# Even-layer round schedule: projection tiles 3, 4 and 5 spread differently among the RWKV steps of the previous round, with the gate of tile 3 taken earlier on ACT and DVE

A Trainium2 kernel in raw Bass, reviewed for correctness before it was run.

## The reference

~~~python
import jax, jax.numpy as jnp
from jax import lax
import numpy as np
D_MODEL = 1024
BATCH = 1
SEQ = 512
DEPTH = 2
P_DIM = 256
N_EVEN = (DEPTH + 1) // 2
N_ODD = DEPTH // 2
EPS = 1e-6
A_HEADS = 8
A_HEAD_DIM = 128
A_WIDTH = A_HEADS * A_HEAD_DIM
A_CHUNK = 64
B_HEADS = 16
B_HEAD_DIM = 64
B_WIDTH = B_HEADS * B_HEAD_DIM
B_RANK_W = 64
B_RANK_A = 64
B_LN_EPS = 64e-5
RW_SLAB = 3 * B_WIDTH + B_RANK_W + B_RANK_A
EV_WIDTH = A_WIDTH + B_WIDTH
EV_IN = 3 * A_WIDTH + RW_SLAB + EV_WIDTH
C_HEADS = 8
C_HEAD_DIM = 64
C_WIDTH = C_HEADS * C_HEAD_DIM
C_BLOCK = 256
C_TOPK = 3
C_QCHUNK = 16
D_BLOCKS = 8
D_BLOCK_DIM = 128
D_WIDTH = D_BLOCKS * D_BLOCK_DIM
D_CONV = 4
LRU_C = 8.0
OD_WIDTH = C_WIDTH + D_WIDTH
OD_IN = 3 * C_WIDTH + D_WIDTH + OD_WIDTH
kernel_name = 'hybrid_hgrn2_rwkv7_moba_rglru_trunk'
def _rmsnorm(x, g):
    xf = x.astype(jnp.float32)
    y = xf * lax.rsqrt(jnp.mean(jnp.square(xf), axis=-1, keepdims=True) + EPS)
    return (y * g.astype(jnp.float32)).astype(x.dtype)
def _shift(z):
    return jnp.pad(z, ((0, 0), (1, 0), (0, 0)))[:, :-1]
def _hgrn2(q, f_logit, i, lb):
    bsz, seq, _ = q.shape
    log_f = jnp.logaddexp(jnp.log(lb), jnp.log1p(-lb) + jax.nn.log_sigmoid(f_logit))
    k = -jnp.expm1(log_f)
    q = jax.nn.silu(q)
    nc = seq // A_CHUNK
    def chunks(z):
        return z.reshape(bsz, nc, A_CHUNK, A_HEADS, A_HEAD_DIM).transpose(1, 0, 3, 2, 4)
    causal = jnp.tril(jnp.ones((A_CHUNK, A_CHUNK), dtype=bool))
    def step(state, inp):
        qc, gc, kc, vc = inp
        G = jnp.cumsum(gc, axis=2)
        diff = jnp.where(causal[:, :, None], G[:, :, :, None, :] - G[:, :, None, :, :], -jnp.inf)
        attn = jnp.einsum('bhtk,bhsk,bhtsk->bhts', qc, kc, jnp.exp(diff))
        o = jnp.einsum('bhts,bhsv->bhtv', attn, vc) + jnp.einsum('bhtk,bhkv->bhtv', qc * jnp.exp(G), state)
        g_last = G[:, :, -1:, :]
        state = jnp.exp(g_last[:, :, 0, :, None]) * state + jnp.einsum('bhsk,bhsv->bhkv', kc * jnp.exp(g_last - G), vc)
        return state, o
    s0 = jnp.zeros((bsz, A_HEADS, A_HEAD_DIM, A_HEAD_DIM), q.dtype)
    _, o = lax.scan(step, s0, (chunks(q), chunks(log_f), chunks(k), chunks(i)))
    return o.transpose(1, 0, 3, 2, 4).reshape(bsz, seq, A_HEADS, A_HEAD_DIM)
def _rwkv7(r, k, v, w_lr, a_lr, w0, w2, a0, a2, k_k, k_a, r_k, ln_g, ln_b):
    bsz, seq, _ = r.shape
    hs = (B_HEADS, B_HEAD_DIM)
    heads = lambda z: z.reshape(bsz, seq, B_HEADS, B_HEAD_DIM)
    w = -jax.nn.softplus(-(w0 + jnp.tanh(w_lr) @ w2)) - 0.5
    decay = jnp.exp(-jnp.exp(w))
    a = jax.nn.sigmoid(a0 + a_lr @ a2)
    r, k, v, a, decay = heads(r), heads(k), heads(v), heads(a), heads(decay)
    kk = k * k_k.reshape(hs)
    kk = kk / jnp.maximum(jnp.linalg.norm(kk, axis=-1, keepdims=True), 1e-12)
    k = k * (1.0 + (a - 1.0) * k_a.reshape(hs))
    def step(state, inp):
        rt, wt, kt, vt, kkt, at = inp
        sa = jnp.einsum('bhvk,bhk->bhv', state, -kkt)
        state = state * wt[:, :, None, :] + sa[..., None] * (kkt * at)[:, :, None, :] + vt[..., None] * kt[:, :, None, :]
        return state, jnp.einsum('bhvk,bhk->bhv', state, rt)
    tm = lambda z: jnp.moveaxis(z, 1, 0)
    s0 = jnp.zeros((bsz, B_HEADS, B_HEAD_DIM, B_HEAD_DIM), r.dtype)
    _, y = lax.scan(step, s0, (tm(r), tm(decay), tm(k), tm(v), tm(kk), tm(a)))
    y = jnp.moveaxis(y, 0, 1)
    mu = jnp.mean(y, axis=-1, keepdims=True)
    var = jnp.mean(jnp.square(y - mu), axis=-1, keepdims=True)
    y = (y - mu) * lax.rsqrt(var + B_LN_EPS) * ln_g.reshape(hs) + ln_b.reshape(hs)
    y = y + jnp.sum(r * k * r_k.reshape(hs), axis=-1, keepdims=True) * v
    return y.reshape(bsz, seq, B_WIDTH)
def _moba(q, k, v):
    bsz, seq, _ = q.shape
    nb = -(-seq // C_BLOCK)
    sp = nb * C_BLOCK
    nq = sp // C_QCHUNK
    topk = min(C_TOPK, nb)
    scale = C_HEAD_DIM ** -0.5
    def heads(z):
        z = jnp.pad(z, ((0, 0), (0, sp - seq), (0, 0)))
        return z.reshape(bsz, sp, C_HEADS, C_HEAD_DIM).transpose(0, 2, 1, 3)
    qh, kh, vh = heads(q), heads(k), heads(v)
    kb = kh.reshape(bsz, C_HEADS, nb, C_BLOCK, C_HEAD_DIM)
    vb = vh.reshape(bsz, C_HEADS, nb, C_BLOCK, C_HEAD_DIM)
    qblk = jnp.arange(sp) // C_BLOCK
    gate = jnp.einsum('bhtd,bhnd->bhtn', qh, jnp.mean(kb, axis=3)).astype(jnp.float32)
    gate = jnp.where(jnp.arange(nb)[None, :] < qblk[:, None], gate, -jnp.inf)
    _, idx = lax.top_k(gate, topk)
    valid = idx < qblk[:, None]
    to_chunks = lambda z: jnp.moveaxis(z.reshape(bsz, C_HEADS, nq, C_QCHUNK, z.shape[-1]), 2, 0)
    bi = jnp.arange(bsz)[:, None, None, None]
    hi = jnp.arange(C_HEADS)[None, :, None, None]
    key_off = jnp.arange(C_BLOCK)
    q_off = jnp.arange(C_QCHUNK)
    def attend(args):
        qc, ic, vc_, start = args
        k_sel = kb[bi, hi, ic]
        v_sel = vb[bi, hi, ic]
        blk = start // C_BLOCK
        k_own = lax.dynamic_index_in_dim(kb, blk, axis=2, keepdims=False)
        v_own = lax.dynamic_index_in_dim(vb, blk, axis=2, keepdims=False)
        s_sel = jnp.einsum('bhqd,bhqjkd->bhqjk', qc, k_sel).astype(jnp.float32) * scale
        s_sel = jnp.where(vc_[..., None], s_sel, -jnp.inf).reshape(bsz, C_HEADS, C_QCHUNK, topk * C_BLOCK)
        s_own = jnp.einsum('bhqd,bhkd->bhqk', qc, k_own).astype(jnp.float32) * scale
        causal = (blk * C_BLOCK + key_off)[None, :] <= (start + q_off)[:, None]
        s_own = jnp.where(causal, s_own, -jnp.inf)
        prob = jax.nn.softmax(jnp.concatenate([s_sel, s_own], axis=-1), axis=-1).astype(v.dtype)
        p_sel = prob[..., :topk * C_BLOCK].reshape(bsz, C_HEADS, C_QCHUNK, topk, C_BLOCK)
        p_own = prob[..., topk * C_BLOCK:]
        return jnp.einsum('bhqjk,bhqjkd->bhqd', p_sel, v_sel) + jnp.einsum('bhqk,bhkd->bhqd', p_own, v_own)
    starts = jnp.arange(nq, dtype=jnp.int32) * C_QCHUNK
    o = lax.map(attend, (to_chunks(qh), to_chunks(idx), to_chunks(valid), starts))
    o = o.transpose(1, 2, 0, 3, 4).reshape(bsz, C_HEADS, sp, C_HEAD_DIM)[:, :, :seq]
    return o.transpose(0, 2, 1, 3).reshape(bsz, seq, C_WIDTH)
def _rglru(xr, conv_w, conv_b, wa, ba, wx, bx, lam):
    bsz, seq, _ = xr.shape
    xf = xr.astype(jnp.float32)
    xc = lax.conv_general_dilated(xf, conv_w.astype(jnp.float32)[:, None, :], window_strides=(1,),
                                  padding=[(D_CONV - 1, 0)], dimension_numbers=('NWC', 'WIO', 'NWC'),
                                  feature_group_count=D_WIDTH) + conv_b
    blocks = xc.reshape(bsz, seq, D_BLOCKS, D_BLOCK_DIM)
    r = jax.nn.sigmoid(jnp.einsum('bsnd,nde->bsne', blocks, wa).reshape(bsz, seq, D_WIDTH) + ba)
    i = jax.nn.sigmoid(jnp.einsum('bsnd,nde->bsne', blocks, wx).reshape(bsz, seq, D_WIDTH) + bx)
    log_a = -LRU_C * r * jax.nn.softplus(-lam)
    a = jnp.exp(log_a)
    b = jnp.sqrt(-jnp.expm1(2.0 * log_a)) * (i * xc)
    def combine(lhs, rhs):
        return lhs[0] * rhs[0], rhs[0] * lhs[1] + rhs[1]
    _, h = lax.associative_scan(combine, (a, b), axis=1)
    return h
def _even_layer(x, norm_g, w_in, w_out, lb, hg_norm, mu, w0, w2, a0, a2, k_k, k_a, r_k, ln_g, ln_b):
    bsz, seq, _ = x.shape
    h = _rmsnorm(x, norm_g)
    z = (h @ w_in).astype(jnp.float32)
    za, zb, gate = jnp.split(z, [3 * A_WIDTH, 3 * A_WIDTH + RW_SLAB], axis=-1)
    qa, fa, ia = jnp.split(za, 3, axis=-1)
    zb = zb + (_shift(zb) - zb) * mu
    rb, kb, vb, wlr, alr = jnp.split(zb, [B_WIDTH, 2 * B_WIDTH, 3 * B_WIDTH, 3 * B_WIDTH + B_RANK_W], axis=-1)
    oa = _rmsnorm(_hgrn2(qa, fa, ia, lb), hg_norm.reshape(A_HEADS, A_HEAD_DIM)).reshape(bsz, seq, A_WIDTH)
    ob = _rwkv7(rb, kb, vb, wlr, alr, w0, w2, a0, a2, k_k, k_a, r_k, ln_g, ln_b)
    y = jnp.concatenate([oa, ob], axis=-1) * jax.nn.silu(gate)
    return y.astype(x.dtype) @ w_out
def _odd_layer(x, norm_g, w_in, w_out, conv_w, conv_b, wa, ba, wx, bx, lam):
    h = _rmsnorm(x, norm_g)
    z = h @ w_in
    qc, kc, vc, xd, gate = jnp.split(z, [C_WIDTH, 2 * C_WIDTH, 3 * C_WIDTH, 3 * C_WIDTH + D_WIDTH], axis=-1)
    oc = _moba(qc, kc, vc).astype(jnp.float32)
    od = _rglru(xd, conv_w, conv_b, wa, ba, wx, bx, lam)
    y = jnp.concatenate([oc, od], axis=-1) * jax.nn.silu(gate.astype(jnp.float32))
    return y.astype(x.dtype) @ w_out
def setup_inputs(seed: int = 0) -> dict:
    key = jax.random.key(seed)
    ks = iter(jax.random.split(key, 40))
    nrm = lambda shape, scale: scale * jax.random.normal(next(ks), shape, jnp.float32)
    gain = lambda shape: 1.0 + 0.1 * jax.random.normal(next(ks), shape, jnp.float32)
    uni = lambda shape, lo, hi: jax.random.uniform(next(ks), shape, jnp.float32, lo, hi)
    a8 = uni((N_ODD, D_WIDTH), 0.9, 0.999)
    sig = a8 ** (1.0 / LRU_C)
    lam = jnp.log(sig) - jnp.log1p(-sig)
    return {
        'x': nrm((BATCH, SEQ, D_MODEL), 1.0),
        'p': nrm((DEPTH, BATCH, SEQ, P_DIM), 1.0),
        'ev_norm': gain((N_EVEN, D_MODEL)),
        'ev_w_in': nrm((N_EVEN, D_MODEL, EV_IN), D_MODEL ** -0.5),
        'ev_w_out': nrm((N_EVEN, EV_WIDTH, D_MODEL), EV_WIDTH ** -0.5),
        'hg_lb_logits': 1.0 + nrm((N_EVEN, A_WIDTH), 0.5),
        'hg_norm': gain((N_EVEN, A_WIDTH)),
        'rw_mu': uni((N_EVEN, RW_SLAB), 0.0, 1.0),
        'rw_w0': uni((N_EVEN, B_WIDTH), -6.5, -1.5),
        'rw_w2': nrm((N_EVEN, B_RANK_W, B_WIDTH), 0.5 * B_RANK_W ** -0.5),
        'rw_a0': nrm((N_EVEN, B_WIDTH), 0.1),
        'rw_a2': nrm((N_EVEN, B_RANK_A, B_WIDTH), B_RANK_A ** -0.5),
        'rw_k_k': 0.85 + nrm((N_EVEN, B_WIDTH), 0.05),
        'rw_k_a': 1.0 + nrm((N_EVEN, B_WIDTH), 0.05),
        'rw_r_k': nrm((N_EVEN, B_WIDTH), 0.1),
        'rw_ln_g': gain((N_EVEN, B_WIDTH)),
        'rw_ln_b': nrm((N_EVEN, B_WIDTH), 0.01),
        'od_norm': gain((N_ODD, D_MODEL)),
        'od_w_in': nrm((N_ODD, D_MODEL, OD_IN), D_MODEL ** -0.5),
        'od_w_out': nrm((N_ODD, OD_WIDTH, D_MODEL), OD_WIDTH ** -0.5),
        'lru_conv_w': nrm((N_ODD, D_CONV, D_WIDTH), D_CONV ** -0.5),
        'lru_conv_b': nrm((N_ODD, D_WIDTH), 0.01),
        'lru_wa': nrm((N_ODD, D_BLOCKS, D_BLOCK_DIM, D_BLOCK_DIM), D_BLOCK_DIM ** -0.5),
        'lru_ba': nrm((N_ODD, D_WIDTH), 0.01),
        'lru_wx': nrm((N_ODD, D_BLOCKS, D_BLOCK_DIM, D_BLOCK_DIM), D_BLOCK_DIM ** -0.5),
        'lru_bx': nrm((N_ODD, D_WIDTH), 0.01),
        'lru_lambda': lam,
        'ple_proj': nrm((DEPTH, P_DIM, D_MODEL), P_DIM ** -0.5),
        'ple_gate': nrm((DEPTH, D_MODEL, D_MODEL), D_MODEL ** -0.5),
        'ple_norm': gain((DEPTH, D_MODEL)),
        'final_norm': gain((D_MODEL,)),
    }
def reference(x, p, ev_norm, ev_w_in, ev_w_out, hg_lb_logits, hg_norm, rw_mu, rw_w0, rw_w2, rw_a0, rw_a2,
              rw_k_k, rw_k_a, rw_r_k, rw_ln_g, rw_ln_b, od_norm, od_w_in, od_w_out, lru_conv_w, lru_conv_b,
              lru_wa, lru_ba, lru_wx, lru_bx, lru_lambda, ple_proj, ple_gate, ple_norm, final_norm):
    s = jax.nn.softmax(hg_lb_logits.astype(jnp.float32), axis=0)
    lower_bounds = jnp.maximum(jnp.cumsum(s, axis=0) - s[0], 0.0)
    for i in range(DEPTH):
        j = i // 2
        if i % 2 == 0:
            x = x + _even_layer(x, ev_norm[j], ev_w_in[j], ev_w_out[j], lower_bounds[j], hg_norm[j], rw_mu[j],
                                rw_w0[j], rw_w2[j], rw_a0[j], rw_a2[j], rw_k_k[j], rw_k_a[j], rw_r_k[j],
                                rw_ln_g[j], rw_ln_b[j])
        else:
            x = x + _odd_layer(x, od_norm[j], od_w_in[j], od_w_out[j], lru_conv_w[j], lru_conv_b[j],
                               lru_wa[j], lru_ba[j], lru_wx[j], lru_bx[j], lru_lambda[j])
        x = x + (p[i] @ ple_proj[i]) * jax.nn.sigmoid(_rmsnorm(x, ple_norm[i]) @ ple_gate[i])
    return _rmsnorm(x, final_norm)
_drawn_inputs = setup_inputs
def setup_inputs(seed=0):
    import zlib
    import numpy as np
    out = dict(_drawn_inputs(seed))
    spreads = {}
    factors = {'rw_w2': 8.0,
     'rw_a0': 4.62,
     'rw_k_k': 17.207,
     'rw_k_a': 3.231,
     'rw_ln_b': 8.0,
     'lru_conv_b': 3.638,
     'lru_ba': 64.0,
     'lru_bx': 64.0}
    for name, (base, spread) in spreads.items():
        noise = np.random.default_rng([zlib.crc32(name.encode()), seed]).standard_normal(out[name].shape)
        drawn = base * np.exp(spread * noise) if base else spread * noise
        out[name] = __import__('jax').numpy.asarray(drawn.astype(out[name].dtype))
    for name, factor in factors.items():
        out[name] = (out[name] * factor).astype(out[name].dtype)
    return out
~~~

## The kernel before

This version passed the check below.

Parts that the change does not touch are left out, as marked.

~~~python
from contextlib import ExitStack
import numpy as np
import concourse.bass as bass
from concourse import mybir
F32 = mybir.dt.float32
F32R = mybir.dt.float32r
U8 = mybir.dt.uint8
ALU = mybir.AluOpType
ACT = mybir.ActivationFunctionType
T = 512
D = 1024
P = 128
KC = D // P
CH = 4
L = T // CH
RC = 8
RL = T // RC
EPS = 1e-6
LN_EPS = 64e-5
KAPPA = float(np.exp(-0.5))
LN2 = float(np.log(2.0))
EV_ROUNDS = 8
OD_ROUNDS = 4
TILES = 8
LEVELS = 7
N_MASK = LEVELS * 2 * P + T + P + 7 * P + 2 * RL
EV_UNITS = 2 * (TILES * EV_ROUNDS + 1)
# ... lines 28 to 31 left out
U_ODD = U_PRJ1 + 4
U_OUT1 = U_ODD + 2 * TILES * OD_ROUNDS
U_GAT1 = U_OUT1 + 3 * KC
N_UNITS = U_GAT1 + 2 * KC
ODD_OUTPUTS = (0, 1, 2, 4, 5, 6, 7, 8, 9, 3, 10, 11)
SLOTS = 4
(MU_K, MU_R, MU_V, W0, A0, K_K, K_A, R_K, LN_G, LN_B, LB_LOGIT, HG_G,
 OMU_K, OMU_R, OMU_V, LB, OLB) = range(17)
N_EV, N_EVP = 12, 17
CW0, CW1, CW2, CW3, CONV_B, BA, BX, LAM, CNEG, CPOS = range(10)
N_OD, N_ODP = 8, 10
PER_ROUND = dict(
# ... lines 44 to 70 left out
def bank_turn(i, j):
# ... lines 72 to 75 left out
    return j // 2
def freed(i, j):
    return count(f"free{j % 2}", i, bank_turn(i, j))
def trunk(nc, xT, pT, wall, par_e, par_o, gains, w2a2, lru_w, masks, out):
    ctx = ExitStack()
    with ctx:
        def sb(name, shape, dt=F32):
            return ctx.enter_context(nc.sbuf_tensor(name, shape, dt))
        sem = {n: ctx.enter_context(nc.semaphore(n)) for n in PER_ROUND}
        raw_loaded = [ctx.enter_context(nc.semaphore(f"raw_loaded{i}")) for i in range(SLOTS)]
        x_loaded = [ctx.enter_context(nc.semaphore(f"x_loaded{i}")) for i in range(4)]
        masks_loaded = ctx.enter_context(nc.semaphore("masks_loaded"))
        x_again = ctx.enter_context(nc.semaphore("x_again"))
        const_loaded = ctx.enter_context(nc.semaphore("const_loaded"))
        w2_loaded = ctx.enter_context(nc.semaphore("w2_loaded"))
        lru_loaded = ctx.enter_context(nc.semaphore("lru_loaded"))
        p_loaded = ctx.enter_context(nc.semaphore("p_loaded"))
        stored = ctx.enter_context(nc.semaphore("stored"))
        vector_copies = ctx.enter_context(nc.semaphore("vector_copies"))
        splits = ctx.enter_context(nc.semaphore("splits"))
# ... lines 96 to 110 left out
        psum = ctx.enter_context(nc.psum_tensor("psum", [P, 8, T], F32))
# ... lines 112 to 230 left out
        def _(pool):
            def split_unit(g, slot, first=False):
                u = g * SLOTS + slot
                pool.wait_ge(raw_loaded[slot], 16 * (g + 1))
# ... lines 235 to 249 left out
        def _(pe):
# ... lines 251 to 268 left out
            def tile(r, j, unit0, free, first_free, stage=None):
                half_tile(r, j, 0, unit0, free, first_free, stage)
                half_tile(r, j, 1, unit0, free, first_free, stage)
            def part_tile(i, j, first, end, stage=None):
                o = bank[j % 2][:, :]
                turn = bank_turn(i, j)
                if first == 0:
                    if turn:
                        pe.wait_ge(sem[f"free{j % 2}"], count(f"free{j % 2}", i, turn - 1))
                    elif not (isinstance(i, int) and i == 0):
                        pe.wait_ge(sem[f"free{j % 2}"], count(f"free{j % 2}", i - 1, 3))
                for c in range(first, end):
                    u = tile_unit(i, j) + c // 4
                    slot = (u if isinstance(i, int) else 2 * j + c // 4) % SLOTS
                    if c % 4 == 0 or c == first:
                        pe.wait_ge(sem["w_ready"], u + 1)
                    if stage is not None:
# ... lines 286 to 329 left out
            def token_rows(r, n, head):
                if n == 0:
                    pe.wait_ge(sem["rw_bonus"], count("rw_bonus", r))
                    if head:
                        pe.wait_ge(sem["free1"], freed(r + 1, 1))
                    else:
                        pe.wait_ge(sem["prj_evac"], count("prj_evac", 0, 1))
                elif n == 1:
                    if head:
                        pe.wait_ge(sem["free0"], freed(r + 1, 2))
                else:
                    pe.wait_ge(sem["rw_tok"], count("rw_tok", r, n - 1))
                    if n == 2:
                        pe.wait_ge(sem["rw_ops"], count("rw_ops", r, 3))
                o = bank[1 if n == 0 else 0]
                for p in range(4):
                    at = slice(p * P, (p + 1) * P)
                    if n == 0:
                        last = mm(o[:, at], wv[:, at], centre)
                    elif n == 3:
                        g, grp = p // 2, p % 2
                        last = pe.transpose(o[:, at], ar[:, g, 2 * grp:2 * grp + 2, 0, :], ident)
# ... lines 352 to 412 left out
            def value_rows(r):
                pe.wait_ge(sem["rw_masked"], count("rw_masked", r, 4))
                pe.wait_ge(sem["rw_tok"], count("rw_tok", r, 0))
                for grp in range(2):
                    for e, q, g, p in in_group(grp):
                        last = mm(bank[2 + g][rows[q], P * grp + 64 * e:P * grp + 64 * e + 64], rw_m[rows[g], e, p, 4, :],
                                  v_tok[rows[g], e, p, :])
                last.then_inc(sem["rw_g"], 1)
            def state_sums(r, first):
                if first:
                    pe.wait_ge(sem["rw_ge"], count("rw_ge", r))
                    pe.wait_ge(sem["rw_tok"], count("rw_tok", r, 2))
                for p in range(4):
                    for g in range(2):
                        for e in range(2):
                            o = bank[2 + g][rows[e], 64 * p:64 * p + 64]
                            if first:
                                mm(o, rw_m[rows[g], e, p, 3, :], v_tok[rows[g], e, p, :], p == 0, False)
                            else:
                                last = mm(o, rw_m[rows[g], e, p, 2, :], uw[rows[g], p // 2, p % 2, e, 0, :], False, True)
                if not first:
                    last.then_inc(sem["rw_nu"], 1)
            def output_sums(r, first):
                for p in range(4):
                    for g in range(2):
                        for e in range(2):
                            o = bank[2 + g][rows[e], 256 + 64 * p:256 + 64 * p + 64]
                            if first:
                                mm(o, v_tok[rows[g], e, p, :], rw_m[rows[g], e, p, 5, :], False, False)
                            else:
                                mm(o, uw[rows[g], p // 2, p % 2, e, 0, :], rw_m[rows[g], e, p, 1, :], False, False)
            def solved_rows(r, grp):
                pe.wait_ge(sem["rw_x"], count("rw_x", r, 10 + grp))
                if grp == 0:
                    pe.wait_ge(sem["rw_tok"], count("rw_tok", r, 3))
                for e, q, g, p in in_group(grp):
                    last = mm(bank[4 + 2 * grp + q][rows[g], P * e:P * e + P], pt[rows[q], grp, g, 1, e, :],
                              ga[rows[q], g, grp, e, :, :])
                last.then_inc(sem["rw_uw"], 1)
            def transitions(r):
# ... lines 453 to 459 left out
                last.then_inc(sem["rw_mr"], 1)
            def hop(r, c):
                if c == 1:
                    pe.wait_ge(sem["rw_np"], count("rw_np", r))
# ... lines 464 to 475 left out
            def hg_values(r):
                pe.wait_ge(sem["free0"], freed(r, 4))
                pe.wait_ge(sem["hg_masked"], count("hg_masked", r, 0))
                for c in range(CH):
                    last = pe.transpose(H0[:, c * L:(c + 1) * L], hv[:, c * L:(c + 1) * L], ident)
                last.then_inc(sem["hg_vt"], 1)
            def hg_level(r, lvl):
# ... lines 483 to 486 left out
                if lvl == 2:
                    pe.wait_ge(sem["hg_vtok"], count("hg_vtok", r))
                elif lvl > 2:
                    pe.wait_ge(sem["hg_masked"], count("hg_masked", r, lvl - 2))
                keys = hk if lvl == 0 else kr[:, lvl % 4, :]
# ... lines 492 to 504 left out
                    last = mm(H1[64:P, odd], hk[:, odd], hq[:, odd])
                last.then_inc(sem["hg_qk"], 1)
            def hg_keys(r):
                pe.wait_ge(sem["hg_lvl"], count("hg_lvl", r, 7))
                pe.wait_ge(sem["hg_even"], count("hg_even", r, 13))
                pe.wait_ge(sem["hg_masked"], count("hg_masked", r, 6))
                for c in range(CH - 1):
                    last = pe.transpose(H0[:, c * L:(c + 1) * L], kr[:, 3, c * L:(c + 1) * L], ident)
                last.then_inc(sem["hg_kt"], 1)
            def hg_changes(r):
                pe.wait_ge(sem["hg_ktok"], count("hg_ktok", r))
                for c in range(CH - 1):
                    last = mm(H0[:, c * L:(c + 1) * L], h_ktok[:, c * L:(c + 1) * L], h_vtok[:, c * L:(c + 1) * L])
                last.then_inc(sem["hg_kv"], 1)
            def hg_outputs(r):
                pe.wait_ge(sem["hg_masked"], count("hg_masked", r, 7))
                for c in range(CH):
                    at = slice(c * L, (c + 1) * L)
                    mm(H1[:, at], h_vtok[:, at], attn[:, at], c == 0, c == 0)
                for c in range(1, CH):
                    at = slice(c * L, (c + 1) * L)
                    pe.wait_ge(sem["hg_state"], count("hg_state", r, c - 1))
                    last = mm(H1[:, at], h_state[:, (c - 1) * P:c * P], qp[:, 3, at], False, True)
                last.then_inc(sem["hg_o"], 1)
            def hg_norm(r):
                pe.wait_ge(sem["hg_sq"], count("hg_sq", r))
                mm(H0[:, :], ones, hk).then_inc(sem["hg_ssq"], 1)
            def even_round(i, head=True, pair=True):
                r = i - 1
                first = is_first(i)
                def t(j, start=0, end=KC):
                    if head or j == 3:
                        part_tile(i, j, start, end, 0 if first and j == 3 else None)
                def level(lvl):
                    if head:
                        hg_level(i, lvl)
                def embedding(m):
                    if not head:
                        if m == 0:
                            pe.wait_ge(sem["free0"], count("free0", EV_ROUNDS - 1, 3))
                            pe.wait_ge(sem["free1"], freed(EV_ROUNDS, 3))
                        else:
                            pe.wait_ge(sem["prj_evac"], count("prj_evac", 0, m - 1))
                        if m == 2:
                            pe.wait_ge(sem["rw_tok"], count("rw_tok", r, 3))
                        embed(0, m, U_PRJ0, (0, 1))
                if pair:
                    low_rank(r)
                if first or not head:
                    t(3)
                t(0, 0, 4)
                if pair:
                    key_norm(r)
                    hg_norm(r)
                t(0, 4, KC)
                if pair and not is_first(r):
                    head_var(r - 1)
                t(1, 0, 4)
                if pair:
                    bonus(r)
                t(1, 4, KC)
                t(2)
                embedding(0)
                embedding(1)
                if pair:
                    products(r)
                    turned_products(r)
                    token_rows(r, 0, head)
                    token_rows(r, 1, head)
                    inverse_pt(r, 1, 0)
                    inverse_pt(r, 1, 1)
                    key_products(r, 0)
                    inverse_n(r, 1, 0)
                    inverse_n(r, 1, 1)
                    key_products(r, 1)
                    for lvl in range(2, 5):
                        inverse_pt(r, lvl, 0)
                        inverse_pt(r, lvl, 1)
                        if lvl == 4:
                            value_rows(r)
                        elif head:
                            t(3, lvl - 2, lvl - 1)
                        inverse_n(r, lvl, 0)
                        inverse_n(r, lvl, 1)
                        if lvl < 4:
                            token_rows(r, lvl, head)
                        elif head:
                            t(3, 2, 3)
                    inverse_pt(r, 5, 0)
                    inverse_pt(r, 5, 1)
                    if head:
                        t(3, 3, 4)
                    inverse_last(r, 0)
                    inverse_last(r, 1)
                    state_sums(r, True)
                    output_sums(r, True)
                    solved_rows(r, 0)
                    solved_rows(r, 1)
                if head and not first:
                    t(3, 4, 6)
                embedding(2)
                if pair:
                    transitions(r)
                    output_sums(r, False)
                    state_sums(r, False)
                if head and not first:
                    t(3, 6, KC)
                embedding(3)
                for c in range(1, 5):
                    if pair:
                        hop(r, c)
                    t(4, 2 * c - 2, 2 * c)
                if pair:
                    hop(r, 5)
                t(5, 0, 2)
                if pair:
                    hop(r, 6)
                t(5, 2, 4)
                level(0)
                level(1)
                if pair:
                    state_outputs(r)
                if head:
                    hg_values(i)
                t(5, 4, KC)
                level(2)
                level(3)
                t(6)
                level(4)
                level(5)
                t(7, 0, 4)
                level(6)
                if head:
                    hg_diagonal(i)
                    hg_keys(i)
                t(7, 4, 6)
                if head:
                    hg_changes(i)
                t(7, 6, KC)
                if head:
                    hg_outputs(i)
            for i in range(EV_ROUNDS):
                even_round(i, pair=i > 0)
            even_round(EV_ROUNDS, head=False)
            head_var(EV_ROUNDS - 1)
            def out_projection(stage, unit0, n_chunks, y_from):
                ring = lambda c: (c - n_chunks) % 8
                for c in range(n_chunks - 4):
                    pe.wait_ge(sem["y_split"], count("y_split", 0, y_from + c))
                    for half in range(2):
                        if stage == 2 and c == 0 and half == 1:
                            pe.wait_ge(sem["mo_y"], count("mo_y", OD_ROUNDS - 1))
                        u = unit0 + 2 * c + half
# ... lines 658 to 672 left out
            def gate_projection(stage, unit0):
                for c in range(4):
                    pe.wait_ge(sem["h_ready"], count("h_ready", stage, c))
                    for half in range(2):
                        u = unit0 + 2 * c + half
                        pe.wait_ge(sem["w_ready"], count("w_ready", u))
                        for k in range(4):
                            n = 4 * half + k
                            if c == 0 and n < 7:
                                pe.wait_ge(sem["x_added"], count("x_added", stage - 1, n + 1))
                            elif c == 0:
                                pe.wait_ge(sem["ln_done"], count("ln_done", stage))
                            last = split_products(bank[(n + 1) % 8], u % SLOTS, k, h_split[:, c, :], h_split[:, KC + c, :],
# ... lines 686 to 719 left out
            def mo_scores(r, qt):
                w = (qt + 1) * L
                if qt:
                    pe.wait_ge(sem["mo_exp"], count("mo_exp", r, 2 * qt - 1))
                elif not (isinstance(r, int) and r == 0):
                    pe.wait_ge(sem["ru_i"], count("ru_i", r - 1, 1))
                pe.wait_ge(sem["ofree1"], count("ofree1", r, 0))
# ... lines 727 to 765 left out
            def odd_round(i):
                first = isinstance(i, int) and i == 0
                for j in range(4):
                    tile(i, j, U_ODD, "ofree", first and j < 2, 2 if first and j == 0 else None)
                ru_gates(i, 0)
                mo_scores(i, 0)
# ... lines 772 to 793 left out
        def _(act):
            def f(o, i, func, bias=0.0, scale=1.0, **kw):
                return act.activation(o, i, func, bias=bias, scale=scale, **kw)
            def tile_done(r, j, unit0=None):
                act.wait_ge(sem["units_done"], (tile_unit(r, j) if unit0 is None else r * 2 * TILES + unit0 + 2 * j) + 2)
            def is_first(r):
# ... lines 800 to 827 left out
            def output_high(unit0, n_chunks, y_from, rows, c):
                if c == 0:
                    act.wait_ge(sem["units_done"], EV_UNITS if unit0 == U_OUT0 else unit0)
                elif c == 6:
                    act.wait_ge(sem["units_done"], unit0)
                if c >= 8:
# ... lines 834 to 851 left out
            def level_copies(r, lvl):
# ... lines 853 to 856 left out
                if lvl >= 4:
                    act.wait_ge(sem["hg_qk"], count("hg_qk", r, lvl - 4))
                elif lvl == 3 and not is_first(r):
                    act.wait_ge(sem["hg_kt"], count("hg_kt", r - 1))
                keys = hk if lvl == 1 else kr[:, (lvl - 1) % 4, :]
                f(halves(qp[:, lvl % 4, :], m)[0], halves(qp[:, (lvl - 1) % 4, :], m)[0], ACT.Copy).then_inc(sem["hg_even"], 1)
                f(halves(kr[:, lvl % 4, :], m)[1], halves(keys, m)[1], ACT.Copy).then_inc(sem["hg_even"], 1)
            def shifted(i, n, j):
                tile_done(i, j)
                if n == 0:
                    act.wait_ge(sem["cur_e"], count("cur_e", i))
                    if is_first(i):
                        act.wait_ge(sem["free1"], freed(0, 3))
                    else:
                        act.wait_ge(sem["free1"], freed(i - 1, 7))
                else:
                    act.wait_ge(sem[f"free{(j - 1) % 2}"], freed(i, j - 1))
                f(shift[:, 1:T + 1], bank[j % 2][:, :], ACT.Copy, scale=cur_e[:, MU_K + n:MU_K + n + 1]).then_inc(sem["shifted"], 1)
            def token_rows(r, n):
                act.wait_ge(sem["rw_tr"], count("rw_tr", r, n))
                if n == 3:
                    f(ga.rearrange("p g r e s t -> p (g r e) s t")[:, :, 1, :], bank[0].rearrange("p (c t) -> p c t", t=64),
                      ACT.Copy).then_inc(sem["rw_tok"], 1)
                    return
                dst = (v_tok, rw_m[:, :, :, 2, :], rw_m[:, :, :, 3, :])[n]
                f(dst, bank[1 if n == 0 else 0].rearrange("p (c e t) -> p e c t", e=2, c=4), ACT.Copy).then_inc(sem["rw_tok"], 1)
            def inverse_pt(r, lvl, grp):
                act.wait_ge(sem["rw_pt"], count("rw_pt", r, 2 * (lvl - 1) + grp))
# ... lines 885 to 908 left out
            def even_round(i, head=True, pair=True):
# ... lines 910 to 914 left out
                if is_first(i):
                    tile_done(0, 3)
                    act.wait_ge(sem["zeroed"], count("zeroed", 0))
                    f(shift[:, 1:T + 1], bank[1][:, :], ACT.Copy, scale=mu_lr[:, 0:1]).then_inc(sem["lr_shift"], 1)
                    act.wait_ge(sem["free1"], freed(0, 3))
                    f(lr[0:64, :], lr[0:64, :], ACT.Tanh).then_inc(sem["lr_ready"], 1)
                if pair:
                    act.wait_ge(sem["cur_r"], count("cur_r", r))
                    act.wait_ge(sem["rw_wx"], count("rw_wx", r))
                    f(e_neg[:, :, 1:RL + 1], R0[:, :].rearrange("p (c t) -> p c t", c=RC), ACT.Sigmoid, bias=cur_r[:, W0:W0 + 1]).then_inc(sem["rw_sw"], 1)
                    act.wait_ge(sem["rw_ax"], count("rw_ax", r))
                    f(w_a, R1[:, :], ACT.Sigmoid, bias=cur_r[:, A0:A0 + 1]).then_inc(sem["rw_av"], 1)
                    if head:
                        act.dma_start(w2_slot[0:64, 0, :], w2a2[bass.ds(i, 1), 0:64, :]).then_inc(w2_loaded, 16)
# ... lines 929 to 944 left out
                if not head:
                    tile_done(i, 3)
                    act.wait_ge(sem["free1"], freed(i - 1, 3))
                    f(sig_a, bank[1][:, :], ACT.Sigmoid).then_inc(sem["sig_gb"], 1)
                    split_embedding(0, EV_UNITS)
                    embedding_tiles(0, 0, U_PRJ0, (0, 1))
                    embedding_tiles(0, 1, U_PRJ0, (0, 1))
                if head:
                    tile_done(i, 0)
                    f(sig_b, bank[0][:, :], ACT.Sigmoid).then_inc(sem["sig_q"], 1)
                if pair:
                    if is_first(r):
                        act.wait_ge(sem["zeroed"], count("zeroed", 0))
                    f(xinv.rearrange("p r (n t) -> p (r n) t", t=64), ident64.unsqueeze(1).to_broadcast([P, RC, RL]),
                      ACT.Copy).then_inc(sem["rw_reset"], 1)
                if head:
                    tile_done(i, 1)
                    if pair and not is_first(r):
                        act.wait_ge(sem["free1"], freed(i - 1, 3))
                    f(sig_a, bank[1][:, :], ACT.Sigmoid).then_inc(sem["sig_f"], 1)
                    act.wait_ge(sem["free0"], freed(i, 0))
                    f(sig_b, bank[1][:, :], ACT.Sigmoid, scale=-1.0).then_inc(sem["free1"], 1)
                    tile_done(i, 2)
                    act.wait_ge(sem["fk"], count("fk", i, 0))
                    f(sig_a, bank[0][:, :], ACT.Sigmoid).then_inc(sem["sig_ga"], 1)
                if pair:
                    token_rows(r, 0)
                    token_rows(r, 1)
                    for lvl in range(1, 6):
                        inverse_pt(r, lvl, 0)
                        inverse_pt(r, lvl, 1)
                        if lvl in (2, 3):
                            token_rows(r, lvl)
                        elif lvl == 4:
                            value_rows(r)
                    solved_rows(r)
                if not head:
                    for c in range(3):
                        high(c)
                    embedding_tiles(0, 2, U_PRJ0, (0, 1))
                if head:
                    level_copies(i, 1)
                if pair:
                    transitions(r)
                if head:
                    level_copies(i, 2)
                    if pair:
                        tile_done(i, 3)
                        act.wait_ge(sem["free0"], freed(i, 2))
                        f(sig_a, bank[1][:, :], ACT.Sigmoid).then_inc(sem["sig_gb"], 1)
                    level_copies(i, 3)
                    tile_done(i, 4)
                    if pair:
                        act.wait_ge(sem["hg_vt"], count("hg_vt", r))
                    f(hv, bank[0][:, :], ACT.Copy).then_inc(sem["free0"], 1)
                    level_copies(i, 4)
                    act.wait_ge(sem["hg_vt"], count("hg_vt", i))
                    f(h_vtok, H0[:, :], ACT.Copy).then_inc(sem["hg_vtok"], 1)
                    shifted(i, 0, 5)
                    level_copies(i, 5)
                if pair:
                    if not head:
                        for c in range(3, 6):
                            high(c)
                        embedding_tiles(0, 3, U_PRJ0, (0, 1))
                    out_squares(r)
                    if not head:
                        act.dma_start(x, xT).then_inc(x_again, 16)
                if head:
                    act.wait_ge(sem["free1"], freed(i, 5))
                    f(t1, wk, ACT.Square, scale=cur_e[:, K_K:K_K + 1]).then_inc(sem["rw_ksq"], 1)
                    level_copies(i, 6)
                    shifted(i, 1, 6)
                    level_copies(i, 7)
                    act.wait_ge(sem["hg_kt"], count("hg_kt", i))
                    f(h_ktok[:, 0:3 * L], H0[:, 0:3 * L], ACT.Copy).then_inc(sem["hg_ktok"], 1)
                    shifted(i, 2, 7)
                    act.wait_ge(sem["hg_o"], count("hg_o", i))
                    f(hk, H1[:, :], ACT.Square).then_inc(sem["hg_sq"], 1)
            even_round(0, pair=False)
            even_round(1)
            with act.Fori(2, EV_ROUNDS) as i:
                even_round(i)
# ... lines 1028 to 1039 left out
            def gates(stage, between=None):
                for n in range(KC):
                    if n == 2 and between:
                        between()
                    act.wait_ge(sem["gate_z"], count("gate_z", stage // 2, n))
                    f(sg[:, n % 2, :], sg[:, n % 2, :], ACT.Sigmoid).then_inc(sem["gate_sig"], 1)
                    if n:
                        squares(stage + 1, n - 1)
# ... lines 1048 to 1098 left out
            def odd_round(i, last=False):
# ... lines 1100 to 1103 left out
                act.dma_start(lru_slot, lru_w[i] if isinstance(i, int) else lru_w[bass.ds(i, 1), :, :, :]).then_inc(lru_loaded, 16)
                tile_done(i, 0, U_ODD)
                lru_input(i, 0)
                tile_done(i, 1, U_ODD)
                act.wait_ge(sem["conv_pad"], count("conv_pad", 0))
                f(mq, bank[1][:, :], ACT.Copy).then_inc(sem["ofree1"], 1)
                if not is_first(i):
                    lru_scales(i - 1)
                    lru_roots(i - 1)
                tile_done(i, 3, U_ODD)
                f(mv, bank[1][:, :], ACT.Copy).then_inc(sem["ofree1"], 1)
                weights(i, 0)
# ... lines 1116 to 1118 left out
                for n in range(2 * CH):
# ... lines 1120 to 1122 left out
                    if n == 0:
                        tile_done(i, 4, U_ODD)
                        lru_input(i, 1)
                for b in range(2):
                    at = 6 if b == 0 else 2
                    act.wait_ge(sem["ru_r_mm"], count("ru_r_mm", i, b))
                    f(u_r[b], bank[at][:, :], ACT.Sigmoid, bias=cur_o[:, BA, b:b + 1]).then_inc(sem["ru_r"], 1)
                    act.wait_ge(sem["ru_i_mm"], count("ru_i_mm", i, b))
                    f(u_i[b], bank[at + 1][:, :], ACT.Sigmoid, bias=cur_o[:, BX, b:b + 1]).then_inc(sem["ru_i"], 1)
                if last:
                    output_high(U_OUT1, 4 + KC, 2 * KC, ODD_OUTPUTS, 0)
# ... lines 1134 to 1136 left out
                for n, free in ((0, ("ofree1", 2)), (1, ("ofree0", 3)), (2, ("ofree1", 3))):
                    act.wait_ge(sem[free[0]], count(free[0], i, free[1]))
                    f(osig[:, n, :], og[:, n, :], ACT.Sigmoid).then_inc(sem["o_sig"], 1)
            odd_round(0)
            with act.Fori(1, OD_ROUNDS - 1) as i:
# ... lines 1142 to 1155 left out
        def _(dve):
            def is_first(r):
                return isinstance(r, int) and r == 0
            def tile_done(r, j, unit0=0):
                dve.wait_ge(sem["units_done"], r * 2 * TILES + unit0 + 2 * j + 2)
            def stt(o, a, scalar, b, op0, op1):
# ... lines 1162 to 1240 left out
            def masked_copy(dst, mask, src):
                dve.sem_inc(vector_copies, 1)
                return dve.copy_predicated(dst, mask, src)
            def gated(i, j, ready, sig, dst):
                dve.wait_ge(sem[ready], count(ready, i - 1 if j == 3 else i))
                if j == 3 and not is_first(i - 1):
                    dve.wait_ge(sem["rw_y"], count("rw_y", i - 2))
                dve.tensor_tensor(dst, bank[j % 2][:, :], sig, ALU.mult).then_inc(sem[f"free{j % 2}"], 1)
            def mixed(i, n, j, dst):
                dve.wait_ge(sem["shifted"], count("shifted", i, n))
                stt(dst, bank[j % 2][:, :], cur_e[:, OMU_K + n:OMU_K + n + 1], shift[:, 0:T], ALU.mult, ALU.add).then_inc(sem[f"free{j % 2}"], 1)
            def level(r, lvl, parts=(0, 1)):
                if lvl == 0:
                    dve.wait_ge(sem["fk"], count("fk", r, 1))
# ... lines 1255 to 1276 left out
            def masked(r, lvl):
# ... lines 1278 to 1280 left out
                if lvl == LEVELS - 1:
                    dve.tensor_copy(halves(attn[0:64], 64)[1], halves(bank[4][0:64], 64)[1]).then_inc(sem["hg_masked"], 1)
                elif lvl < LEVELS:
                    m = 1 << lvl
                    _, dst = halves(attn, m)
# ... lines 1286 to 1389 left out
            def pair_out(r, cur):
# ... lines 1391 to 1397 left out
                stt(y[:, KC + r, :] if isinstance(r, int) else y[:, bass.ds(r + KC, 1), :].rearrange("p a t -> p (a t)"),
                           y_sq, cur[:, LN_B:LN_B + 1], g_b, ALU.add, ALU.mult).then_inc(sem["rw_y"], 1)
            def even_round(i, head=True, pair=True):
                r = i - 1
# ... lines 1402 to 1426 left out
                if head:
                    gated(i, 0, "sig_q", sig_b, hq)
                if pair:
                    head_out(r)
                    if not is_first(r):
                        pair_out(r - 1, cur_t)
                    bonus(r)
                if not head:
                    split_embedding(0)
                    gated(i, 3, "sig_gb", sig_a, g_b)
                if head:
                    dve.wait_ge(sem["free1"], freed(i, 1))
                    if pair:
                        dve.wait_ge(sem["hg_y"], count("hg_y", r))
                    dve.tensor_scalar(hf, sig_a, cur_e[:, OLB:OLB + 1], cur_e[:, LB:LB + 1], ALU.mult, ALU.add).then_inc(sem["fk"], 1)
                    dve.tensor_scalar(hk, sig_b, cur_e[:, OLB:OLB + 1], None, ALU.mult).then_inc(sem["fk"], 1)
                    level(i, 0)
                    gated(i, 2, "sig_ga", sig_a, g_a)
                if pair:
                    dve.wait_ge(sem["rw_reset"], count("rw_reset", r))
                    for grp in range(2):
                        strict(r, grp)
                        inverse_start(r, grp)
                    upto(r)
                    inverse_pt(r, 1, 0)
                    inverse_pt(r, 1, 1)
                    for lvl in range(1, 5):
                        inverse_n(r, lvl, 0)
                        inverse_n(r, lvl, 1)
                        if lvl <= 2:
                            key_masks(r, lvl - 1)
                        inverse_pt(r, lvl + 1, 0)
                        inverse_pt(r, lvl + 1, 1)
                    inverse_last(r, 0)
                    inverse_last(r, 1)
                    solved_rows(r)
                def between(what, *args):
                    if head:
                        what(i, *args)
                between(level, 1)
                if pair:
                    state_sums(r)
                    hop_add(r, 1)
                    state_readers(r)
                    between(level, 2, (0,))
                    hop_state(r, 1)
                    hop_add(r, 2)
                    between(level, 2, (1,))
                    hop_state(r, 2)
                    hop_add(r, 3)
                    between(level, 3, (0,))
                    hop_state(r, 3)
                    hop_add(r, 4)
                    between(level, 3, (1,))
                    hop_state(r, 4)
                    hop_add(r, 5)
                    if head:
                        gated(i, 3, "sig_gb", sig_a, g_b)
                    hop_state(r, 5)
                    hop_add(r, 6)
                    hop_state(r, 6)
                    between(masked, 0)
                else:
                    level(i, 2)
                    level(i, 3)
                    masked(i, 0)
                if not head:
                    for c in range(4):
                        low(c)
                if head:
                    masked(i, 1)
                    level(i, 4)
                    mixed(i, 0, 5, wk)
                    level(i, 5)
                    masked(i, 2)
                    masked(i, 3)
                    level(i, 6)
                    mixed(i, 1, 6, wr)
                    masked(i, 4)
                    level(i, 7)
                    masked(i, 5)
                    masked(i, 6)
                    masked(i, 7)
                    states(i)
                    mixed(i, 2, 7, wv)
            even_round(0, pair=False)
            even_round(1)
            with dve.Fori(2, EV_ROUNDS) as i:
                even_round(i)
            even_round(EV_ROUNDS, head=False)
            pair_out(EV_ROUNDS - 1, cur_r)
# ... lines 1518 to 1591 left out
            def gate_tile(i, n, j):
                tile_done(i, j, U_ODD)
                dve.tensor_copy(og[:, n, :], bank[j % 2][:, :]).then_inc(sem[f"ofree{j % 2}"], 1)
            def gate(i, n):
# ... lines 1596 to 1613 left out
            def odd_round(i, last=False):
# ... lines 1615 to 1620 left out
                if not is_first(i):
                    lru_differences(i - 1)
                tile_done(i, 2, U_ODD)
                dve.tensor_copy(mk, bank[0][:, :]).then_inc(sem["ofree0"], 1)
                if not is_first(i):
# ... lines 1626 to 1670 left out
def kernel(**inputs):
# ... lines 1672 to 1729 left out
    for lvl in range(LEVELS):
# ... lines 1731 to 1734 left out
        m8[:, lvl * 256:(lvl + 1) * 256] = np.tile(pairs, (1, 4))
        if lvl < 6:
# ... lines 1737 to 1739 left out
            m8[:, 2432 + lvl * P:2432 + (lvl + 1) * P] = np.tile(pairs, (1, 4))
            if lvl == 5:
                pairs = (row // (2 * m) == late[None] // (2 * m)) & (row % (2 * m) < m)
                m8[:, 3200:3328] = np.tile(pairs, (1, 4))
    m8[:, 1792:2304] = np.tile(np.eye(P), (1, 4))
# ... lines 1745 to 1760 left out
    d = {n: nc.dram_tensor(n, v.shape, mybir.dt.from_np(v.dtype), kind="ExternalInput").ap() for n, v in arrays.items()}
    out = nc.dram_tensor("out", (P, KC, T), F32, kind="ExternalOutput").ap()
# ... lines 1763 to 1767 left out
~~~

## The change

The change fills TensorE's idle time in the even rounds. While the triangular inverse of pair `r` runs, PE waits on ACT and DVE copies, so single chunks of tile 3, and then the first chunks of tile 4, are placed between the inverse steps. Tile 3 now finishes inside the inverse, so its sigmoid on ACT and `gated(i, 3, ...)` on DVE move ahead of `solved_rows`, which frees bank 1 for tile 5 during the hops. HGRN2 levels 0 and 1 move up between hops 4 and 5 to cover the latency of the state chain.

~~~diff
--- before.py
+++ after.py
@@ -534,8 +534,11 @@
                 first = is_first(i)
                 def t(j, start=0, end=KC):
                     if head or j == 3:
                         part_tile(i, j, start, end, 0 if first and j == 3 else None)
+                def filler(j, start, end):
+                    if head:
+                        part_tile(i, j, start, end)
                 def level(lvl):
                     if head:
                         hg_level(i, lvl)
                 def embedding(m):
@@ -573,56 +576,65 @@
                     token_rows(r, 1, head)
                     inverse_pt(r, 1, 0)
                     inverse_pt(r, 1, 1)
                     key_products(r, 0)
+                    pe.wait_ge(sem["rw_tok"], count("rw_tok", r, 0))
+                    filler(3, 0, 1)
                     inverse_n(r, 1, 0)
                     inverse_n(r, 1, 1)
                     key_products(r, 1)
+                    filler(3, 1, 2)
                     for lvl in range(2, 5):
                         inverse_pt(r, lvl, 0)
                         inverse_pt(r, lvl, 1)
                         if lvl == 4:
                             value_rows(r)
-                        elif head:
-                            t(3, lvl - 2, lvl - 1)
+                        filler(3, 2 * lvl - 2, 2 * lvl - 1)
                         inverse_n(r, lvl, 0)
                         inverse_n(r, lvl, 1)
                         if lvl < 4:
                             token_rows(r, lvl, head)
-                        elif head:
-                            t(3, 2, 3)
+                        filler(3, 2 * lvl - 1, 2 * lvl)
                     inverse_pt(r, 5, 0)
                     inverse_pt(r, 5, 1)
-                    if head:
-                        t(3, 3, 4)
+                    filler(4, 0, 1)
                     inverse_last(r, 0)
                     inverse_last(r, 1)
+                    filler(4, 1, 2)
                     state_sums(r, True)
                     output_sums(r, True)
                     solved_rows(r, 0)
                     solved_rows(r, 1)
-                if head and not first:
-                    t(3, 4, 6)
+                else:
+                    t(4, 0, 2)
+                t(4, 2, 4)
                 embedding(2)
                 if pair:
                     transitions(r)
                     output_sums(r, False)
                     state_sums(r, False)
-                if head and not first:
-                    t(3, 6, KC)
+                t(4, 4, 6)
                 embedding(3)
-                for c in range(1, 5):
-                    if pair:
-                        hop(r, c)
-                    t(4, 2 * c - 2, 2 * c)
-                if pair:
-                    hop(r, 5)
-                t(5, 0, 2)
-                if pair:
-                    hop(r, 6)
-                t(5, 2, 4)
+                if pair:
+                    hop(r, 1)
+                t(4, 6, 7)
+                if pair:
+                    hop(r, 2)
+                t(4, 7, KC)
+                t(5, 0, 1)
+                if pair:
+                    hop(r, 3)
+                t(5, 1, 2)
+                if pair:
+                    hop(r, 4)
                 level(0)
                 level(1)
+                if pair:
+                    hop(r, 5)
+                t(5, 2, 3)
+                if pair:
+                    hop(r, 6)
+                t(5, 3, 4)
                 if pair:
                     state_outputs(r)
                 if head:
                     hg_values(i)
@@ -976,8 +988,12 @@
                         if lvl in (2, 3):
                             token_rows(r, lvl)
                         elif lvl == 4:
                             value_rows(r)
+                    if head:
+                        tile_done(i, 3)
+                        act.wait_ge(sem["free0"], freed(i, 2))
+                        f(sig_a, bank[1][:, :], ACT.Sigmoid).then_inc(sem["sig_gb"], 1)
                     solved_rows(r)
                 if not head:
                     for c in range(3):
                         high(c)
@@ -987,12 +1003,8 @@
                 if pair:
                     transitions(r)
                 if head:
                     level_copies(i, 2)
-                    if pair:
-                        tile_done(i, 3)
-                        act.wait_ge(sem["free0"], freed(i, 2))
-                        f(sig_a, bank[1][:, :], ACT.Sigmoid).then_inc(sem["sig_gb"], 1)
                     level_copies(i, 3)
                     tile_done(i, 4)
                     if pair:
                         act.wait_ge(sem["hg_vt"], count("hg_vt", r))
@@ -1458,8 +1470,10 @@
                         inverse_pt(r, lvl + 1, 0)
                         inverse_pt(r, lvl + 1, 1)
                     inverse_last(r, 0)
                     inverse_last(r, 1)
+                    if head:
+                        gated(i, 3, "sig_gb", sig_a, g_b)
                     solved_rows(r)
                 def between(what, *args):
                     if head:
                         what(i, *args)
@@ -1479,10 +1493,8 @@
                     hop_add(r, 4)
                     between(level, 3, (1,))
                     hop_state(r, 4)
                     hop_add(r, 5)
-                    if head:
-                        gated(i, 3, "sig_gb", sig_a, g_b)
                     hop_state(r, 5)
                     hop_add(r, 6)
                     hop_state(r, 6)
                     between(masked, 0)
~~~

## The check

The check is the build for the chip, then a run in the instruction-level simulator with its race detector on. The run must end, and the outputs must be finite and agree with the reference within bounds. The ways it can end:

A. it passes
B. a data race: two accesses to the same memory (SBUF, PSUM or DRAM) that nothing orders, a PSUM bank conflict among them
C. a semaphore race: a wait that different increments can meet, or an increment or clear that is not ordered with a wait and can change what the wait sees
D. deadlock or hang: instructions wait on each other for ever, whether the build finds the cycle, the simulator stops, or the run times out
E. NaN or inf turns up in an output or on the way
F. wrong values: finite, but they differ from the reference by more than the check allows
G. a read of memory that was never written or still holds another tile's data, or an access out of bounds
H. the build refuses the kernel: no space, an operand or instruction that the hardware rules do not allow, or a check of the builder such as low-precision accumulation
I. the chip stops the program with an error

## The review, before the run

**Chunk coverage.**
- With `pair` and `head`, tile 3 gets chunks 0 and 1 around `inverse_n(r, 1, ..)`. The loop then adds `2*lvl-2` and `2*lvl-1`, that is 2,3, 4,5 and 6,7 for lvl 2, 3 and 4.
- Tile 4 gets 0, 1, 2–4, 4–6, 6 and 7. Tile 5 gets 0, 1, 2, 3 and the unchanged `t(5, 4, KC)`.
- Round 0 takes `else: t(4, 0, 2)`, which pairs with `if pair`; its tile 3 still runs at the top.
- Round 8 (`head=False`) must not repeat tile 3. `filler` tests only `head`, so it does nothing there, and `t(4, ..)` and `t(5, ..)` are skipped too.
- Units still run in ascending order, so `w_ready`, `units_done` and the four weight slots keep their meaning.

**Bank 1: token rows 0, then tile 3.** Tile 3 now starts before `inverse_n(r, 1, 0)`, where PE may not yet have waited on ACT. ACT may still be reading `token_rows(r, 0)` from bank 1. The added `pe.wait_ge(sem["rw_tok"], count("rw_tok", r, 0))` closes this. ACT reaches that copy without needing later PE work. `key_products(r, 1)` now runs while tile 3 is open. It cannot live in bank 1, since the old order let tile 3 start with no visible dependence on `key_masks(r, 1)`.

**Bank 0: token rows 3, then tile 4.** This is the place that deserves the least trust. The old tile 4 started after `solved_rows`, which waits for `rw_tok` index 3. `filler(4, 0, 1)` now comes earlier, and its own wait covers only tile 2 through `free0`. The order must come from ACT's program order: `token_rows(r, 3)` precedes ACT's `inverse_pt(r, 4, ..)`. PE's level 5 uses level 4's result, so it must come after a wait for that ACT copy. ACT completes in order, so bank 0 has been read by then. The old tile 3 start at level 2 appears to have used the same kind of chain.

**Other steps that might share bank 0.** `transitions` now runs with tile 4 open. In the last round it follows `embedding(2)`, which uses banks 0 and 1. Unlike `token_rows`, it takes no `head` argument for a different previous owner, so it evidently stays off those banks. `state_sums` and `output_sums` use banks 2 and 3; `solved_rows` uses 4 to 7. The body of `inverse_last` is not shown, but it most naturally uses the inverse's own banks.

**`sig_a` and `g_b`.** ACT's earlier sigmoid keeps `tile_done(i, 3)` and the wait on `freed(i, 2)`, so DVE has finished reading `sig_a` for tile 2. `gated` waits for `sig_gb`. It writes `g_b` after `pair_out(r - 1)` on the same engine and still waits for `rw_y` of `i - 2`.

**Deadlock.**
- ACT waits for tile 3 after its level 5 copies. PE issued tile 3's last chunk before level 5, so that is already on its way.
- DVE waits for `sig_gb` before `solved_rows`, and ACT's path there needs nothing from DVE after `inverse_last`.
- Tile 5 waits for `free1` of tile 3, which DVE now gives before the hops. In round 0 the predecessor is tile 1.
- PE's level 1 needs DVE `level(i, 1)` and ACT `level_copies(i, 1)`. Both come before hop 1's work, so placing it ahead of hop 5 makes no cycle.

**Levels 0 and 1 against the hops.** Previously these levels followed hop 6 with only `t(5, 2, 4)` between, while DVE could still be reading hop 6's result. That makes separate banks likely. An unseen wait on the last hop in `hg_level` would deadlock now, but nothing shown suggests one.

**Semaphore counts.** `sig_gb` and `free1` still get one increment each for tile 3 per round. `free0` and `free1` have ACT and DVE as incrementers, but each next tile starts only after the previous release, so the increments stay ordered.

**Numerics.** Chunk order in each accumulation is unchanged, and the first chunk opens the bank after its earlier reader. No shapes or dtypes change.

Chances: A 81%, B 7%, C 1%, D 5%, E 1%, F 3%, G 1%, H 1%, I 0%.

Forecast: A.

## The result

The version passed the check. It also gave the right result on a Trainium2 chip.

## An earlier try

An earlier version of this change failed with a data race:

~~~text
PsumBankConflict: PSUM bank conflict (core 0): PE WRITE(psum) and the earlier Activation READ(psum) both use PSUM bank 1, partitions 0-31, and nothing orders them: the earlier instruction is Activation instruction #67 and engine PE is only synchronized with Activation instructions through #66. Two engines may not access one 2048-byte PSUM bank within the same 32-partition quadrant at the same time, reads included and whether or not their bytes overlap (here partitions 0-127 on Activation and 0-127 on PE): the bank is one single-ported RAM per partition and the hardware does not arbitrate. On trn2 the NEFF runs to completion and NRT reports TRAINIUM_NC_ERROR_TYPE_PSUM_COLLISION (NRT_EXEC_COMPLETED_WITH_ERR, code 1004), a colliding read can return corrupted data and a colliding Activation or DVE write is mostly dropped; measured for every pairing of a PE write, an Activation read or write and a DVE read or write in one block, clean across quadrants and across banks. Order the two with a semaphore wait, or put them on different banks. (neuron-cc's scheduler fences such pairs, in a pass concourse does not run; Tile serializes the accesses to each PSUM bank.)
[cut]
~~~

From that version to this one:

~~~diff
--- before.py
+++ after.py
@@ -571,18 +571,19 @@
                 embedding(1)
                 if pair:
                     products(r)
                     turned_products(r)
                     token_rows(r, 0, head)
                     token_rows(r, 1, head)
                     inverse_pt(r, 1, 0)
                     inverse_pt(r, 1, 1)
                     key_products(r, 0)
+                    pe.wait_ge(sem["rw_tok"], count("rw_tok", r, 0))
                     filler(3, 0, 1)
                     inverse_n(r, 1, 0)
                     inverse_n(r, 1, 1)
                     key_products(r, 1)
                     filler(3, 1, 2)
                     for lvl in range(2, 5):
                         inverse_pt(r, lvl, 0)
                         inverse_pt(r, lvl, 1)
                         if lvl == 4:
~~~

## Which parts matter

Each of these was run through the same check:

- the change without its part at lines 577 to 580 (from `inverse_n(r, 1, 0)`) of the kernel before: gave wrong values ("output 0 (1, 512, 1024): relative error 2.118e-01 (under 2e-2 is asked for); farthest at (0, 455, 431): 0.14354775846004486 for 1.6366242170333862")
- the change without its part at lines 980 to 994 (from `solved_rows(r)`) of the kernel before: deadlocked ("DeadlockException: Deadlock detected! / simulate(): machine quiescent with 50 timeline(s) still parked — deadlock: /   core 0 I-10605: parked on SemWait { wait: SyncWait { sync_type: semaphore, id: 133, ant_name: Some("sig_gb"), wait_mode: sem_ge_imm, wait_value: Some(1), wait_reg: None }, receive_overhead_ns: 7 }")

## Why

**Bank 1, from token rows 0 to tile 3.** PE's `token_rows(r, 0, head)` writes bank 1 (`bank[1 if n == 0 else 0]`), and ACT's `token_rows(r, 0)` reads it back and increments `rw_tok`. `filler(3, 0, 1)` then writes bank 1 again.

- `part_tile`'s own wait does not order these two. With `return j // 2`, tile 3 has turn 1 and waits for release 0 of `free1`, which is tile 1's. PE's `token_rows` with n = 0 has already waited for that release through `freed(r + 1, 1)`, so it says nothing about ACT's later read.
- The first waits on `rw_tok` in the shown PE code come at n = 2, in level 2, and in `value_rows`, at level 4. Both are after the new filler.
- The line that orders the pair is `pe.wait_ge(sem["rw_tok"], count("rw_tok", r, 0))`. The earlier try lacked only that line, and the race detector reported a PE write against an ACT read in bank 1, with PE synchronized one ACT instruction short.
- The old first chunk of tile 3 stood after level 2's `inverse_pt` steps and passed without this wait. The waits in between must have ordered it; those lines are left out.

**Chunk coverage.** The two fillers around `inverse_n(r, 1, ..)` give chunks 0 and 1, and levels 2 to 4 give 2 to 7. Without the part at lines 577 to 580, the run ended with a relative error of 2.118e-01. Tile 3 then starts at chunk 2, so two chunks are missing, and so is whatever chunk 0 does to open the accumulation. The run does not separate these two. It does show that no wait noticed the gap.

**The moved sigmoid.** In the DVE code, `gated(i, 3, ...)` now stands before `solved_rows(r)`.

- In the run without the ACT part, ACT's increment of `sig_gb` stood after its `solved_rows(r)`, `level_copies(i, 1)`, `transitions(r)` and `level_copies(i, 2)`.
- DVE's wait thus stood ahead of its own solved rows and `level(i, 1)`, while ACT's increment stood behind steps fed by that later work. The simulator parked on `sig_gb` with value 1. By `count(ready, i - 1 ...)`, that is the first such gate, in `even_round(1)`.
- Which ACT wait closed the cycle is in left-out lines.
- In the passing version the sigmoid stands before ACT's `solved_rows(r)`. It needs tile 3, whose chunk 7 PE issues before `inverse_pt(r, 5, 0)`, and the release by `gated(i, 2, ...)`, which is earlier on DVE.

**The DVE move and tile 5.** PE now issues `t(5, 0, 1)` before `hop(r, 3)`. Tile 5 has turn 2 and waits for release 1 of `free1`, which is tile 3's. Had `gated` stayed after `hop_add(r, 5)`, PE would wait at tile 5 ahead of hop 3, and DVE at its own steps for hop 3 (`hop_add(r, 3)` or `hop_state(r, 3)`, whose waits are left out) ahead of `gated`. That should deadlock (not run).

**Bank 0, from token rows 3 to tile 4.** `filler(4, 0, 1)` comes before PE's wait on `rw_tok` index 3 in `solved_rows`, so that wait does not order it. On ACT, `token_rows(r, 3)` precedes `inverse_pt(r, 4, ..)`, and PE's level 5, whose body is left out, should depend on level 4. The pass shows that an order exists; the wait that carries it is left out.

**Buffers and the last round.** The moved sigmoid overwrites `sig_a` only after `freed(i, 2)`. From round 2 on, `gated` overwrites `g_b` only after `rw_y` of `i - 2`; round 1 has no earlier `pair_out` to wait for. In the last round tile 3 runs once, through `if first or not head: t(3)`. `filler` tests `head`, so it does not repeat it; `t` in its place would (not run).

## On a chip

This version also gave the right result on a Trainium2 chip, so what stays open is mainly whether the new schedule is faster, and nothing shown measures that. By the Trainium skill's PSUM page the hardware does not arbitrate a bank shared by two engines, so the orders rest on the race detector's pass more than on one good chip run.

## The review in hindsight

The forecast of A was right. The step that decided it was the one on bank 1: "ACT may still be reading `token_rows(r, 0)` from bank 1. The added `pe.wait_ge(sem["rw_tok"], count("rw_tok", r, 0))` closes this." The earlier try failed exactly there when that line was absent.

The review's chunk count also held. The run without the first two fillers gave wrong values. Its deadlock step placed ACT's sigmoid and DVE's `gated` against `solved_rows` and found that "ACT's path there needs nothing from DVE after `inverse_last`". The run with the sigmoid left in its old place deadlocked on `sig_gb`.

It gave bank 0 the least trust and closed it by ACT's program order and the level 4 to level 5 dependence. That agrees with the pass, though the wait on PE is in left-out lines. The statements about banks of unseen helpers were inferences, and most were worded as such; "It cannot live in bank 1" is firmer than the printed code allows.

## What to carry to other kernels

When work is moved earlier into a PSUM bank that several uses share, look for the wait on the bank's last reader at the new position. A wait on an older release, met before that reader's data was written, does not cover it. When a wait on one engine moves up, place the matching increment on the other engine in code order and check that nothing before it needs work behind the wait. Count the chunks of a split accumulation by hand, since a run with chunks missing ended normally with wrong values.
